# A change to a kernel

A Trainium2 kernel in raw Bass for eight cores. Each change is traced through the code before it is run; then its result is given, and at the end why.

## The inputs

From the reference program:

~~~python
D_MODEL = 1024
BATCH = 8
SEQ = 4096
DEPTH = 1
CHUNK = 64
Q_BLOCK = 128
LRU_WIDTH = 512
LRU_BLOCKS = 8
LRU_BLOCK_DIM = LRU_WIDTH // LRU_BLOCKS
CONV_WIDTH = 4
LRU_C = 8.0
MLA_HEADS = 8
QK_NOPE_DIM = 64
QK_ROPE_DIM = 32
V_HEAD_DIM = 64
Q_LORA_RANK = 384
KV_LORA_RANK = 256
ROPE_THETA = 10000.0
MLA_WIDTH = MLA_HEADS * V_HEAD_DIM
D_MIX = LRU_WIDTH + MLA_WIDTH
IN_COLS = 2 * LRU_WIDTH + Q_LORA_RANK + KV_LORA_RANK + QK_ROPE_DIM
D_FF = 2816
EPS = 1e-6
def setup_inputs(seed: int = 0) -> dict:
    key = jax.random.key(seed)
    ks = iter(jax.random.split(key, 40))
    f32 = jnp.float32
    def nrm(shape, fan_in):
        return jax.random.normal(next(ks), shape, f32) * (fan_in ** -0.5)
    def gain(shape):
        return 1.0 + 0.01 * jax.random.normal(next(ks), shape, f32)
    def bias(shape):
        return 0.01 * jax.random.normal(next(ks), shape, f32)
    L = DEPTH
    x = jax.random.normal(next(ks), (BATCH, SEQ, D_MODEL), f32)
    offset = jax.random.randint(next(ks), (BATCH, 1), 0, 65536, dtype=jnp.int32)
    positions = (offset + jnp.arange(SEQ, dtype=jnp.int32)[None, :]).astype(jnp.int32)
    a0 = jax.random.uniform(next(ks), (L, LRU_WIDTH), f32, 0.9, 0.999)
    sa = a0 ** (1.0 / LRU_C)
    lru_lambda = jnp.log(sa) - jnp.log1p(-sa)
    return {
        "x": x,
        "positions": positions,
        "g_ffn1_pre": gain((L, D_MODEL)),
        "g_ffn1_post": gain((L, D_MODEL)),
        "w_ffn1_gate": nrm((L, D_MODEL, D_FF), D_MODEL),
        "w_ffn1_up": nrm((L, D_MODEL, D_FF), D_MODEL),
        "w_ffn1_down": nrm((L, D_FF, D_MODEL), D_FF),
        "g_mix_pre": gain((L, D_MODEL)),
        "g_mix_post": gain((L, D_MODEL)),
        "w_in": nrm((L, D_MODEL, IN_COLS), D_MODEL),
        "conv_w": nrm((L, CONV_WIDTH, LRU_WIDTH), CONV_WIDTH),
        "conv_b": bias((L, LRU_WIDTH)),
        "w_lru_a": nrm((L, LRU_BLOCKS, LRU_BLOCK_DIM, LRU_BLOCK_DIM), LRU_BLOCK_DIM),
        "b_lru_a": bias((L, LRU_WIDTH)),
        "w_lru_x": nrm((L, LRU_BLOCKS, LRU_BLOCK_DIM, LRU_BLOCK_DIM), LRU_BLOCK_DIM),
        "b_lru_x": bias((L, LRU_WIDTH)),
        "lru_lambda": lru_lambda,
        "q_a_norm": gain((L, Q_LORA_RANK)),
        "w_q_b": nrm((L, Q_LORA_RANK, MLA_HEADS * (QK_NOPE_DIM + QK_ROPE_DIM)), Q_LORA_RANK),
        "kv_a_norm": gain((L, KV_LORA_RANK)),
        "w_kv_b": nrm((L, KV_LORA_RANK, MLA_HEADS * (QK_NOPE_DIM + V_HEAD_DIM)), KV_LORA_RANK),
        "w_out": nrm((L, D_MIX, D_MODEL), D_MIX),
        "g_ffn2_pre": gain((L, D_MODEL)),
        "g_ffn2_post": gain((L, D_MODEL)),
        "w_ffn2_gate": nrm((L, D_MODEL, D_FF), D_MODEL),
        "w_ffn2_up": nrm((L, D_MODEL, D_FF), D_MODEL),
        "w_ffn2_down": nrm((L, D_FF, D_MODEL), D_FF),
    }
~~~

## The kernel

This version passes the check below. Parts that the changes do not touch are left out, as marked.

~~~python
import math
from contextlib import ExitStack
import numpy as np
import concourse.bass as bass
import concourse.mybir as mybir
from concourse.bass_utils import run_bass_kernel_spmd
F32 = mybir.dt.float32
BF16 = mybir.dt.bfloat16
I32 = mybir.dt.int32
AF = mybir.ActivationFunctionType
ALU = mybir.AluOpType
D = 1024
S = 4096
T = 512
NT = S // T
DFF = 2816
EPS = 1e-6
NV = 88
# ... lines 19 to 28 left out
    return c1, float(np.float32(c2)), c3
C1, C2, C3 = _split_2pi()
# ... lines 31 to 37 stand in the diff
def norm_order():
    out = [(("pre", 0), 8)]
    for n in range(NT):
        if n > 0:
            out.append((("prem", n - 1), 8))
        if n < NT - 1:
            out.append((("pre", n + 1), 8))
# ... lines 45 to 54 left out
NORM = {}
# ... lines 56 to 58 left out
    NORM[_m] = len(NORM)
# ... lines 60 to 96 left out
def pre_units(i, v):
    out = []
    if v == 2:
        out.append(("ss", "post", i))
    if v == 14:
        out.append(("ss", "prem", i))
    if 18 <= v < 24:
        out.append(("p", i, v - 18))
    if v == 23:
        out.append(("ss", "q", i))
    if v == 25:
        out.append(("ss", "kv", i))
    if 26 <= v < 30:
        out += [("qp", i, 2 * (v - 26)), ("qp", i, 2 * (v - 26) + 1)]
    if 28 <= v < 32:
# ... lines 112 to 121 stand in the diff
    if 0 <= n - 2 < NT and SLOTS + s < TAIL:
        out.append((n - 2, SLOTS + s))
    if 0 <= n - 1 < NT and s < TAIL:
        out.append((n - 1, s))
    return out
def unit_order():
    out = [(("ss", "pre", 0), (3, 4, 5, 6))]
    def put(banks, *keys):
        out.extend((key, banks) for key in keys)
    def put_attention(banks, a, t):
        nkc = 4 * (a + 1)
        if t < 8 * nkc:
# ... lines 134 to 140 stand in the diff
            for i, v in active(n, s):
                put((3, 4, 5, 6), *pre_units(i, v))
            if s == 20 and n < NT - 1:
                put((3, 4, 5, 6), ("ss", "pre", n + 1))
    for v in range(TAIL):
# ... lines 146 to 152 stand in the diff
            put((3, 4, 5, 6), ("ss", "postm", 0))
        if v == 42:
            put((3, 4, 5, 6), ("ss", "pre", NT))
    for n in range(NT, NF):
        for s in range(SLOTS):
            a, t0, t1 = ATT.get((n, s), (0, 0, 0))
            banks = (0, 1, 2) if t1 > t0 else (0, 1, 2, 3, 4, 5)
# ... lines 160 to 165 stand in the diff
                if 8 <= s < 12:
                    put(banks, ("w", n - 7, 2 * (s - 8)), ("w", n - 7, 2 * (s - 8) + 1))
                if s == 13:
                    put(banks, ("ss", "postm", n - 7))
                if s == 22:
                    put(banks, ("ss", "pre", n + 1))
    out.append((("ss", "post", NF - 1), (0, 1, 2)))
# ... lines 173 to 201 left out
def build():
# ... lines 203 to 209 left out
    vecs = dram_in("vecs", [128, NV])
# ... lines 211 to 233 left out
    YLd = dram("YLd", [NT, 4, 128, T], BF16)
    x3, h13, h23, out3 = [t.rearrange("(c p) t -> p c t", p=128) for t in (xT, h1, h2, outT)]
    with ExitStack() as es:
# ... lines 237 to 240 left out
        def sems(name, n):
            return [sem("%s%d" % (name, k)) for k in range(n)]
        ROW = 104448
        AR = sb("AR", [128, ROW], BF16)
        VEC = sb("VEC", [128, NV], F32)
        ONES = sb("ONES", [128, 128], BF16)
# ... lines 247 to 249 left out
        HALO = sb("HALO", [128, 12], F32)
# ... lines 251 to 255 left out
        def b16(o, n):
            return AR[:, o:o + n]
# ... lines 258 to 268 left out
        RS = f32(29696, T)
# ... lines 270 to 273 left out
        HI = chunks32(40448, 8)
# ... lines 275 to 284 left out
        CVB = [b16(o + 2560, T) for o in LRU0]
# ... lines 286 to 292 left out
        WKV = b16(88576, 2048)
# ... lines 294 to 297 left out
        QTS = chunks16(97792, 4)
        VS = [b16(99840, 640), b16(100480, 640)]
# ... lines 300 to 307 stand in the diff
        def pt(a, k):
            return b16((ATT1 if a else ATT0) + 4096 + T * (k % 4), T)
        def rec(a):
            return f32((ATT1 if a else ATT0) + 2048, T)[96:128, :]
        def ym(a, c):
            return b16((ATT1 if a else ATT0) + 6144 + T * c, T)
        def yl(a, c):
# ... lines 315 to 321 stand in the diff
        d_vec, d_bd, d_pw, d_tbl = sem("d_vec"), sem("d_bd"), sem("d_pw"), sem("d_tbl")
        d_w0 = sems("d_wa", 8)
        d_wb = sems("d_wb", 8)
        d_w = sems("d_w", 4)
        d_cv = sems("d_cv", 4)
        d_hi = sems("d_hi", 8)
        d_xr7 = sems("d_xr7", 8)
        d_xr = sems("d_xr", 3)
        d_o = sems("d_o", 8)
        d_pos = sems("d_pos", 2)
        d_tb = sems("d_tb", 2)
        d_qts = sems("d_qts", 4)
        d_kts = sems("d_kts", 2)
# ... lines 335 to 340 stand in the diff
        s_sq = sem("s_sq")
        s_add = sem("s_add")
        s_ss = sem("s_ss")
        s_rs = sem("s_rs")
# ... lines 345 to 354 left out
        s_const, s_lt, s_vc = sem("s_const"), sem("s_lt"), sem("s_vc")
# ... lines 356 to 360 left out
        s_qm = sem("s_qm")
# ... lines 362 to 365 left out
        s_yl = sem("s_yl")
        s_y = sem("s_y")
# ... lines 368 to 373 left out
        s_vo = sem("s_vo")
# ... lines 375 to 386 left out
        s_wg = sem("s_wg")
# ... lines 388 to 435 left out
        with nc.Block() as block:
            @block.sync
            def _(e):
                loaded = 0
                def load_input(n, c):
# ... lines 441 to 444 left out
                    e.dma_start(out=HI[c], in_=x3[:, c, n * T:n * T + T]).then_inc(d_hi[c], 16)
                def load_input_again(i, c):
                    e.wait_ge(s_xn, 8 * (i + 1) + c + 1)
                    e.dma_start(out=HI[c], in_=x3[:, c, i * T:i * T + T]).then_inc(d_hi[c], 16)
# ... lines 449 to 453 left out
                def load_residual(kind, i, c):
# ... lines 455 to 459 left out
                    elif k == 0:
                        e.wait_ge(s_ss, NORM[("kv", NT - 1)] + 1)
# ... lines 462 to 517 left out
                def load_table(i):
# ... lines 519 to 521 left out
                    else:
                        e.wait_ge(s_qm, 8 * i)
                    e.dma_start(out=TBL[64:128, :], in_=ropeT[:, i * T:i * T + T]).then_inc(d_tbl, 16)
                def first_part(i, v):
                    if 5 <= v < 13:
# ... lines 527 to 535 stand in the diff
                    store_block(k)
# ... lines 537 to 570 left out
                        store("postm", 0, 2 * (v - 37) + 1)
# ... lines 572 to 577 stand in the diff
                                load_residual("post", n - 1, 1)
# ... lines 579 to 600 left out
            def _(e):
# ... lines 602 to 611 left out
                def first_part(i, v):
                    if v == 26:
                        e.wait_ge(s_kr, i + 1)
                        if i > 0:
                            e.wait_ge(d_krs, 16 * i)
                        ta, tb = QM[0]
                        e.tensor_tensor(out=KRS[64:96, :], in0=ta[64:96, :], in1=tb[64:96, :], op=ALU.add).then_inc(s_kra, 1)
                        e.wait_ge(s_kra, i + 1)
                        e.dma_start(out=KRd[i, :, :], in_=KRS[64:96, :]).then_inc(d_krs, 16)
                    if 28 <= v < 32:
                        for h in (2 * (v - 28), 2 * (v - 28) + 1):
                            ta, tb = QM[h % 2]
                            e.wait_ge(s_qm, 8 * i + h + 1)
                            if 2 * i + h // 4 > 0:
                                e.wait_ge(d_qts[h % 4], 16 * (2 * i + h // 4))
                            e.tensor_tensor(out=QTS[h % 4][64:96, :], in0=ta[64:96, :], in1=tb[64:96, :], op=ALU.add).then_inc(s_qr, 1)
                            e.wait_ge(s_qr, 8 * i + h + 1)
                            e.wait_ge(s_qt, 8 * i + h + 1)
                            e.dma_start(out=QTd[i, h, :, :], in_=QTS[h % 4][0:96, :]).then_inc(d_qts[h % 4], 16)
                    if 30 <= v < 34:
                        j = v - 30
                        e.wait_ge(s_kt, 4 * i + j + 1)
                        e.dma_start(out=KTd[i, 2 * j:2 * j + 2, :, :].rearrange("h p t -> (h p) t"), in_=KTS[j % 2]).then_inc(d_kts[j % 2], 16)
                    if 34 <= v < 38:
# ... lines 636 to 646 stand in the diff
                    e.wait_ge(d_vs[0], 16 * 2 * (a + 1))
                    e.wait_ge(d_vs[1], 16 * 2 * (a + 1))
                    e.dma_start(out=KT[a][0:64, :, :], in_=KTd[a, :, :, :].rearrange("h p t -> p h t")).then_inc(d_kv[a % 2], 16)
                    e.dma_start(out=KT[a][64:96, :, :], in_=KRd[a, :, :].unsqueeze(1).broadcast_to([32, 8, T])).then_inc(d_kv[a % 2], 16)
                    e.dma_start(out=VV[a], in_=Vd[a, :, :, :].rearrange("s p x -> p s x")).then_inc(d_kv[a % 2], 16)
                def load_queries(a, h):
                    for b in range(4):
                        e.wait_ge(d_qts[b], 16 * 2 * (a + 1))
# ... lines 655 to 663 stand in the diff
                        if k < 30:
# ... lines 665 to 682 left out
                for v in range(TAIL):
                    for i, w in active(NT, v):
                        first_part(i, w)
                    if v == 0:
                        e.wait_ge(s_h, 8 * (NT - 1))
                        load_keys(0)
                        e.wait_ge(s_dn, 16 * NT)
                        load_queries(0, 0)
                        load_queries(0, 4)
                        load_yl(0)
                    if v == 38:
                        e.wait_ge(s_vo, 4 * NT)
# ... lines 695 to 701 stand in the diff
                    e.wait_ge(s_s, pairs_before(a) + 16 * (a + 1))
# ... lines 703 to 709 left out
            def _(e):
# ... lines 711 to 732 left out
                def score(a, t):
                    h, kc = t // (4 * (a + 1)), t % (4 * (a + 1))
# ... lines 735 to 745 left out
                def value(a, t):
                    nkc = 4 * (a + 1)
                    h, kc = t // nkc, t % nkc
# ... lines 749 to 752 left out
                    e.matmul(ps[0:96, qlo:T], lhsT=values_and_ones(kc, h), rhs=pt(a, t)[:, qlo:T], start=kc == 0, stop=kc == nkc - 1).then_inc(s_pv, 1)
# ... lines 754 to 758 left out
                def main(n, s):
                    a, t0, t1 = ATT.get((n, s), (0, 0, 0))
                    t = t0
                    if s < 22:
                        Wv = wait_block(("gu", n, s))
                        for half in (0, 1):
                            ps = take(("gu"[half], n, s))
                            for kc in range(8):
                                if s == 0 and half == 0:
                                    e.wait_ge(s_xn, 8 * n + kc + 1)
# ... lines 769 to 790 left out
                def project(Wv, o, key, done):
                    ps = take(key)
# ... lines 793 to 800 stand in the diff
                        elif kind == "p":
                            if c == 0:
                                e.wait_ge(s_xm, 8 * i + 8)
                            project(WLAT, 1024 * c, key, s_win)
                        elif kind == "wx":
                            project(WLRU, 2048 * c, key, s_wx)
                        elif kind == "wg":
                            project(WLRU, 2048 * c + 1024, key, s_wg)
                        elif kind == "br":
                            ps = take(key)
                            e.wait_ge(s_cvb, 4 * i + c + 1)
                            e.matmul(ps, lhsT=BD[:, c * 128:c * 128 + 128], rhs=CVB[c % 2], start=True, stop=True)
                        elif kind == "bi":
                            ps = take(key)
                            e.matmul(ps, lhsT=BD[:, 512 + c * 128:640 + c * 128], rhs=CVB[c % 2], start=True, stop=True).then_inc(s_bd, 1)
                        elif kind == "qp":
                            ps = take(key)
                            e.wait_ge(s_qn, 3 * i + 3)
                            for kc in range(3):
                                o = (c * 3 + kc) * 128
                                ins = e.matmul(ps, lhsT=WQ[:, o:o + 128], rhs=QN[kc], start=kc == 0, stop=kc == 2)
                            ins.then_inc(s_qp, 1)
                        elif kind == "kp":
                            ps = take(key)
                            e.wait_ge(s_kvn, 2 * i + 2)
                            for kc in range(2):
                                o = (kc * 4 + c) * 128
                                ins = e.matmul(ps, lhsT=WKV[:, o:o + 128], rhs=KVN[kc], start=kc == 0, stop=kc == 1)
                            ins.then_inc(s_kp, 1)
                        else:
                            ps = take(key)
                            for kc in range(2):
                                ins = e.matmul(ps, lhsT=KVN[kc][:, c * 128:c * 128 + 128], rhs=WKV[:, 1024 + kc * 512:1536 + kc * 512], start=kc == 0, stop=kc == 1)
                            ins.then_inc(s_vp, 1)
                def project_out(a, c):
                    if c % 2 == 0:
                        out_w[0] = wait_block(("wo", a, c // 2))
# ... lines 838 to 845 stand in the diff
                out_w = [None]
                e.wait_ge(s_const, 1)
                sum_up("pre", 0)
                for n in range(NT):
                    for s in range(SLOTS):
                        main(n, s)
                        if n == 1 and s == 18:
# ... lines 853 to 864 stand in the diff
                        project_out(0, v - 24)
                    if v == 34:
                        sum_up("postm", 0)
                    if v == 42:
                        sum_up("pre", NT)
# ... lines 870 to 875 stand in the diff
                            if 8 <= s < 12:
# ... lines 877 to 880 left out
                            if s == 22:
                                sum_up("pre", n + 1)
                sum_up("post", NF - 1)
            @block.scalar
            def _(e):
                ac = Chain()
                def square(m, c, src):
                    if c == 0 and norm_before(m) is not None:
                        e.wait_ge(s_ss, NORM[norm_before(m)] + 1)
                    e.activation(out=squares(m)[c], in_=src, func=AF.Square).then_inc(s_sq, 1)
                def rstd(m, n, dst):
                    k = NORM[m]
                    ps = bank(("ss", m[0], m[1]))
                    e.wait_ge(s_ss, k + 1)
                    e.activation(out=dst, in_=ps, func=AF.Ln, scale=1.0 / n, bias=EPS).then_inc(s_ac, ac.tick())
                    e.wait_ge(s_ac, ac.n)
                    e.activation(out=dst, in_=dst, func=AF.Exp, scale=-0.5).then_inc(s_rs, 1)
                def sines(b):
# ... lines 899 to 902 left out
                    e.activation(out=X, in_=X, func=AF.Sin, scale=VEC[:, 86:87]).then_inc(s_sin, 1)
# ... lines 904 to 929 left out
                def prob(a, t):
                    kc = t % (4 * (a + 1))
# ... lines 932 to 941 left out
                def first_part(i, v):
# ... lines 943 to 972 left out
                    if v == 26:
                        if i > 0:
                            e.wait_ge(s_kvn, 2 * i)
                        rstd(("kv", i), 256, RSKV)
                    if 27 <= v < 31:
                        for h in (2 * (v - 27), 2 * (v - 27) + 1):
                            e.wait_ge(s_qp, 8 * i + h + 1)
                            if 2 * i + h // 4 > 0:
                                e.wait_ge(d_qts[h % 4], 16 * (2 * i + h // 4))
                            e.activation(out=QTS[h % 4][0:64, :], in_=bank(("qp", i, h))[0:64, :], func=AF.Copy).then_inc(s_qt, 1)
                    if 29 <= v < 33:
                        j = v - 29
                        e.wait_ge(s_kp, 4 * i + j + 1)
                        if 2 * i + j // 2 > 0:
                            e.wait_ge(d_kts[j % 2], 16 * (2 * i + j // 2))
                        e.activation(out=KTS[j % 2], in_=bank(("kp", i, j)), func=AF.Copy).then_inc(s_kt, 1)
                    if 33 <= v < 37:
                        s = v - 33
                        e.wait_ge(s_vp, 4 * i + s + 1)
# ... lines 992 to 999 stand in the diff
                    if k == 1:
                        e.wait_ge(s_wx, q + 1)
                        e.wait_ge(s_halo, q + 1)
                        e.activation(out=XL[b][:, 3:3 + T], in_=bank(("wx", i, c)), func=AF.Copy).then_inc(s_xl, 1)
                        e.wait_ge(s_wg, q + 1)
                        if q >= 2:
                            e.wait_ge(s_yl, q - 1)
# ... lines 1007 to 1038 stand in the diff
                            J = 22 * n + s
                            e.wait_ge(s_g, J + 1)
# ... lines 1041 to 1047 left out
                        if n < NT - 1:
                            if 15 <= s < 19:
                                for c in (2 * (s - 15), 2 * (s - 15) + 1):
                                    e.wait_ge(d_hi[c], 16 * (input_load(n + 1) + 1))
# ... lines 1052 to 1082 left out
                for n in range(NT, NF):
                    for s in range(SLOTS):
                        a, t0, t1 = ATT.get((n, s), (0, 0, 0))
                        if s < 22:
# ... lines 1087 to 1089 left out
                            half = t0 + 8 * (t1 - t0) // 16
                            probs(a, t0, half)
                            e.wait_ge(s_g, J + 1)
                            e.wait_ge(s_hid, J - 1)
                            e.activation(out=SG[J % 2], in_=bank(("g", n, s)), func=AF.Tanh, scale=0.5).then_inc(s_si, 1)
                            probs(a, half, t1)
# ... lines 1096 to 1101 stand in the diff
                                mixer_out(n - 7, 2 * (s - 8) + 1)
                            if s == 15:
# ... lines 1104 to 1121 left out
                rstd(("post", NF - 1), 1024, RS)
            @block.vector
# ... lines 1124 to 1136 stand in the diff
                    e.tensor_scalar(out=GP[:, 16:24], in0=VEC[:, 40:48], scalar1=0.5, scalar2=None, op0=ALU.mult)
                    e.tensor_scalar(out=CL[:, 8:12], in0=VEC[:, 73:77], scalar1=0.5, scalar2=None, op0=ALU.mult)
                    e.tensor_scalar(out=CL[:, 12:16], in0=VEC[:, 77:81], scalar1=0.5, scalar2=None, op0=ALU.mult)
                    Y_, E_, Z_, Z2_, P_, Q_ = (LT[:, 4 * k:4 * k + 4] for k in range(6))
                    e.tensor_scalar(out=Y_, in0=VEC[:, 81:85], scalar1=-1.0, scalar2=None, op0=ALU.mult).then_inc(s_vc, vc.tick())
                    e.wait_ge(s_vc, vc.n)
                    e.tensor_tensor(out=Q_, in0=Y_, in1=VEC[:, 81:85], op=ALU.max).then_inc(s_lt, 1)
                    e.wait_ge(s_ex, 1)
                    e.tensor_scalar(out=Q_, in0=E_, scalar1=2.0, scalar2=None, op0=ALU.add).then_inc(s_vc, vc.tick())
# ... lines 1146 to 1152 left out
                    for kk in (11, 9, 7, 5, 3, 1):
# ... lines 1154 to 1156 left out
                        e.tensor_scalar(out=P_, in0=P_, scalar1=1.0 / kk, scalar2=None, op0=ALU.add).then_inc(s_vc, vc.tick())
# ... lines 1158 to 1161 left out
                    e.scalar_tensor_tensor(out=P_, in0=P_, scalar=2.0, in1=Q_, op0=ALU.mult, op1=ALU.add).then_inc(s_vc, vc.tick())
# ... lines 1163 to 1166 left out
                def add(m, j):
                    A, B = squares(m)[2 * j], squares(m)[2 * j + 1]
                    e.wait_ge(s_sq, SQ0[m] + 2 * j + 2)
                    e.tensor_tensor(out=A, in0=A, in1=B, op=ALU.add).then_inc(s_add, 1)
                def normed(n, c0, c1):
                    H = HI if n < NT else HF
                    e.wait_ge(s_rs, NORM[("pre", n)] + 1)
                    if n > 0:
                        e.wait_ge(s_u, 22 * n)
                    for c in range(c0, c1):
                        g = (0 if n < NT else 32) + c
                        e.scalar_tensor_tensor(out=XN[c], in0=H[c], scalar=VEC[:, g:g + 1], in1=RS, op0=ALU.mult, op1=ALU.mult).then_inc(s_xn, 1)
                def finish(kind, i, c):
# ... lines 1180 to 1188 left out
                    if c == 0:
                        e.wait_ge(s_rs, NORM[(kind, i)] + 1)
                    e.scalar_tensor_tensor(out=HF[c], in0=HF[c], scalar=GP[:, g:g + 1], in1=RS, op0=ALU.mult, op1=ALU.mult).then_inc(s_fn, 1)
                    e.wait_ge(s_fn, 8 * q + c + 1)
                    e.wait_ge(landed, 16 * count)
                    e.tensor_tensor(out=HF[c], in0=HF[c], in1=res, op=ALU.add).then_inc(s_h, 1)
                def angles(b):
# ... lines 1196 to 1199 left out
                    e.tensor_scalar(out=X, in0=X, scalar1=VEC[:, 85:86], scalar2=None, op0=ALU.mult).then_inc(s_vc, vc.tick())
                    e.wait_ge(s_vc, vc.n)
                    e.tensor_scalar(out=K, in0=X, scalar1=1.0 / TWO_PI, scalar2=MAGIC, op0=ALU.mult, op1=ALU.add).then_inc(s_vc, vc.tick())
                    e.wait_ge(s_vc, vc.n)
                    e.tensor_scalar(out=K, in0=K, scalar1=MAGIC, scalar2=None, op0=ALU.subtract).then_inc(s_vc, vc.tick())
                    for c in (C1, C2, C3):
                        e.wait_ge(s_vc, vc.n)
                        e.scalar_tensor_tensor(out=X, in0=K, scalar=-c, in1=X, op0=ALU.mult, op1=ALU.add).then_inc(s_vc, vc.tick())
                    e.wait_ge(s_vc, vc.n)
                    e.tensor_scalar(out=X, in0=X, scalar1=PI_CL, scalar2=-PI_CL, op0=ALU.min, op1=ALU.max).then_inc(s_ang, 1)
                def cosines(b):
# ... lines 1211 to 1215 left out
                    e.tensor_scalar(out=X[64:96, :], in0=K[64:96, :], scalar1=-2.0, scalar2=1.0, op0=ALU.mult, op1=ALU.add).then_inc(s_tab, 1)
                def first_part(i, v):
                    n = i + 1
                    if v == 1:
                        add(("post", i), 3)
                    if 4 <= v < 12:
# ... lines 1222 to 1233 stand in the diff
                    if v == 24:
                        add(("kv", i), 0)
                    if v == 25:
# ... lines 1237 to 1244 left out
                        e.wait_ge(s_rs, NORM[("q", i)] + 1)
                        for c in range(3):
                            e.tensor_tensor(out=QN[c], in0=QN[c], in1=RSQ, op=ALU.mult).then_inc(s_qn, 1)
                    if v == 27:
                        e.wait_ge(s_rs, NORM[("kv", i)] + 1)
                        for c in range(2):
                            e.tensor_tensor(out=KVN[c], in0=KVN[c], in1=RSKV, op=ALU.mult).then_inc(s_kvn, 1)
                    if 27 <= v < 31:
                        for h in (2 * (v - 27), 2 * (v - 27) + 1):
# ... lines 1254 to 1257 left out
                                e.wait_ge(s_kra, i + 1)
                            else:
# ... lines 1260 to 1267 stand in the diff
                    if k == 0:
                        e.tensor_copy(out=XL[b][:, 0:3], in_=HALO[:, 3 * c:3 * c + 3]).then_inc(s_halo, 1)
                    elif k == 2:
                        e.wait_ge(s_xl, q + 1)
                        e.tensor_copy(out=HALO[:, 3 * c:3 * c + 3], in_=XL[b][:, T:T + 3])
                        e.tensor_scalar(out=CV[b], in0=XL[b][:, 0:T], scalar1=VEC[:, 53 + c:54 + c], scalar2=VEC[:, 69 + c:70 + c], op0=ALU.mult, op1=ALU.add).then_inc(s_vc, vc.tick())
                        for w in range(1, 4):
                            e.wait_ge(s_vc, vc.n)
                            ins = e.scalar_tensor_tensor(out=CV[b], in0=XL[b][:, w:w + T], scalar=VEC[:, 53 + 4 * w + c:54 + 4 * w + c], in1=CV[b], op0=ALU.mult, op1=ALU.add)
                            if w < 3:
# ... lines 1278 to 1295 stand in the diff
                        e.tensor_tensor(out=II[b], in0=II[b], in1=RR[b], op=ALU.mult).then_inc(s_vc, vc.tick())
                        e.wait_ge(s_vc, vc.n)
                        e.tensor_tensor_scan(out=CV[b], data0=AA[b], data1=II[b], initial=HS[:, c:c + 1], op0=ALU.mult, op1=ALU.add).then_inc(s_vc, vc.tick())
                        e.wait_ge(s_vc, vc.n)
                        e.tensor_copy(out=HS[:, c:c + 1], in_=CV[b][:, T - 1:T])
                        e.wait_ge(s_gl, q + 1)
                        e.tensor_tensor(out=CVB[b], in0=CV[b], in1=GL[b], op=ALU.mult).then_inc(s_yl, 1)
                def normalise(a, h):
# ... lines 1304 to 1307 left out
                    if hh > 0:
                        e.wait_ge(s_y, hh)
# ... lines 1310 to 1319 left out
                    e.tensor_tensor(out=Y[o + 32:o + 64, :], in0=ps[num + 32:num + 64, :], in1=R, op=ALU.mult).then_inc(s_y, 1)
                def normalise_steps(a, steps):
                    nkc = 4 * (a + 1)
# ... lines 1323 to 1334 stand in the diff
                            J = 22 * n + s
                            e.wait_ge(s_si, J + 1)
# ... lines 1337 to 1367 left out
                for n in range(NT, NF):
                    for s in range(SLOTS):
                        if s < 22:
# ... lines 1371 to 1373 left out
                                e.wait_ge(s_dn, 16 * n)
                            e.scalar_tensor_tensor(out=SG[J % 2], in0=SG[J % 2], scalar=1.0, in1=bank(("g", n, s)), op0=ALU.add, op1=ALU.mult).then_inc(s_sg, 1)
# ... lines 1376 to 1381 stand in the diff
                            if 4 <= s < 8:
                                finish("post", n - 1, 2 * (s - 4))
                                finish("post", n - 1, 2 * (s - 4) + 1)
                        if n < NF - 1:
                            if 9 <= s < 13:
                                add(("postm", n - 7), s - 9)
# ... lines 1388 to 1405 left out
def pack_weights(inp):
    f32 = np.float32
    out = {}
    for f, pre in ((1, "w_ffn1"), (2, "w_ffn2")):
# ... lines 1410 to 1451 left out
    def put(col, v):
        v = np.asarray(v, f32).reshape(-1, 128)
        vec[:, col:col + v.shape[0]] = v.T
# ... lines 1455 to 1468 left out
    wx = np.asarray(inp["w_lru_x"][0], f32)
# ... lines 1470 to 1493 left out
~~~

## The check

Each version is built for the chip and then run in the instruction-level simulator with its race detector on. The run must end, and the outputs must be finite and agree with the reference within bounds. A version can fail by a data race, a semaphore race, a deadlock, NaN or inf, wrong values, a read of memory that it has not written, or a refusal by the build. The simulator fills memory that was never written with NaN and refuses most reads of bytes that still belong to an earlier tile.

## Change 1, to the kernel above

~~~diff
--- before.py
+++ after.py
@@ -31,7 +31,7 @@
 PI_CL = float(np.float32(3.1415925))
 NF = 2 * NT
 SLOTS = 30
-TAIL = 47
+TAIL = 48
 LAG = 3
 def pairs_before(a):
     return 16 * a * (a + 1)
@@ -112,10 +112,16 @@
         out.append(("kp", i, v - 28))
     if 32 <= v < 36:
         out.append(("vp", i, v - 32))
-    if v >= 18 and (v - 18) % 6 == 0 and (v - 18) // 6 < 4:
-        out += [("wx", i, (v - 18) // 6), ("wg", i, (v - 18) // 6)]
-    if v >= 22 and (v - 22) % 6 == 0 and (v - 22) // 6 < 4:
-        out += [("br", i, (v - 22) // 6), ("bi", i, (v - 22) // 6)]
+    if i < NT - 1:
+        out += lru_units(i, v - 18)
+    return out
+def lru_units(i, w):
+    out = []
+    for c in range(4):
+        if w == 6 * c:
+            out += [("wx", i, c), ("wg", i, c)]
+        if w == 6 * c + 5:
+            out += [("br", i, c), ("bi", i, c)]
     return out
 def active(n, s):
     out = []
@@ -134,7 +140,7 @@
             put(banks, ("s", a, t))
         if t >= LAG and (t - LAG) % nkc == 0:
             h = (t - LAG) // nkc
-            put((7,) if a == 0 else (6 + h % 2,), ("pv", a, h))
+            put((2, 7) if a == 0 else (6 + h % 2,), ("pv", a, h))
     for n in range(NT):
         for s in range(SLOTS):
             put((0, 1, 2, 7), *([("g", n, s), ("u", n, s)] if s < 22 else [("d", n, s - 22)]))
@@ -146,7 +152,7 @@
         for i, w in active(NT, v):
             put((3, 4, 5, 6), *pre_units(i, w))
         for t in tail_steps(v):
-            put_attention((0, 1, 2), 0, t)
+            put_attention((0, 1), 0, t)
         if 24 <= v < 32:
             put((0, 1, 2), ("w", 0, v - 24))
         if v == 34:
@@ -160,6 +166,8 @@
             put(banks, *([("g", n, s), ("u", n, s)] if s < 22 else [("d", n, s - 22)]))
             for t in range(t0, t1):
                 put_attention((3, 4, 5), a, t)
+            if n == NT:
+                put(banks, *lru_units(NT - 1, s))
             if s == 2 and n > NT:
                 put(banks, ("ss", "post", n - 1))
             if n < NF - 1:
@@ -300,8 +308,9 @@
         SQL = chunks16(101120, 5)
         KV0 = 40448
         KVN0 = 6656
-        KT = [b16(KV0 + KVN0 * b, 4096).rearrange("p (h t) -> p h t", h=8) for b in range(NT)]
-        VV = [b16(KV0 + KVN0 * b + 4096, 2560).rearrange("p (s x) -> p s x", s=4) for b in range(NT)]
+        KVP = [KV0 + KVN0 * b for b in (0, 1, 7, 2, 3, 4, 5, 6)]
+        KT = [b16(KVP[b], 4096).rearrange("p (h t) -> p h t", h=8) for b in range(NT)]
+        VV = [b16(KVP[b] + 4096, 2560).rearrange("p (s x) -> p s x", s=4) for b in range(NT)]
         ATT0, ATT1 = 0, 93696
         def qt(a):
             return b16(ATT1 if a else ATT0, 4096).rearrange("p (h t) -> p h t", h=8)
@@ -315,7 +324,7 @@
             return b16((ATT1 if a else 8192) + T * c, T)
         def values_and_ones(kc, h):
             o = 640 * (kc % 4) + 160 * (h // 2) + 64 * (h % 2)
-            return b16(KV0 + KVN0 * (kc // 4) + 4096 + o, 96)
+            return b16(KVP[kc // 4] + 4096 + o, 96)
         def both_heads(V):
             ap = V[:, 0:64]
             return bass.AP(ap.tensor, ap.offset, [[ROW, 128], [160, 4], [96, 2], [1, 64]])
@@ -335,6 +344,7 @@
         d_krs = sem("d_krs")
         d_vs = sems("d_vs", 2)
         d_yls = sems("d_yls", 2)
+        d_yl7 = sems("d_yl7", 2)
         d_kv = sems("d_kv", 2)
         d_q = sems("d_q", 2)
         d_yl = sem("d_yl")
@@ -527,9 +537,9 @@
                         store("post", i, v - 5)
                     if v == 20:
                         load_table(i)
+                e.dma_start(out=VEC[:], in_=vecs[:, :]).then_inc(d_vec, 16)
                 for c in range(8):
                     load_input(0, c)
-                e.dma_start(out=VEC[:], in_=vecs[:, :]).then_inc(d_vec, 16)
                 load_pos(0)
                 load_pos(1)
                 for k in range(38):
@@ -572,6 +582,10 @@
                 for n in range(NT, NF):
                     for s in range(SLOTS):
                         load_blocks(BLOCK[slot_block(n, s)] + 3)
+                        c, w = divmod(SLOTS * (n - NT) + s - 12, 6)
+                        if w == 0 and 0 <= c < 4:
+                            e.wait_ge(s_yl, 4 * (NT - 1) + c + 1)
+                            e.dma_start(out=YLd[NT - 1, c, :, :], in_=CVB[c % 2]).then_inc(d_yl7[c % 2], 16)
                         if n > NT:
                             if s == 3:
                                 load_residual("post", n - 1, 0)
@@ -636,11 +650,24 @@
                         s = v - 34
                         e.wait_ge(s_vo, 4 * i + s + 1)
                         e.dma_start(out=Vd[i, s, :, :], in_=VS[s % 2]).then_inc(d_vs[s % 2], 16)
-                    if v >= 28 and (v - 28) % 6 == 0 and (v - 28) // 6 < 4:
-                        c = (v - 28) // 6
+                    if i < NT - 1 and v >= 29 and (v - 29) % 6 == 0 and (v - 29) // 6 < 4:
+                        c = (v - 29) // 6
                         e.wait_ge(s_yl, 4 * i + c + 1)
                         e.dma_start(out=YLd[i, c, :, :], in_=CVB[c % 2]).then_inc(d_yls[c % 2], 16)
                 def load_keys(a):
+                    if a == 2:
+                        e.wait_ge(s_qm, 8 * NT)
+                        e.wait_ge(s_vo, 4 * NT)
+                    if a == 3:
+                        e.wait_ge(d_kts[0], 16 * 2 * NT)
+                        e.wait_ge(d_kts[1], 16 * 2 * NT)
+                        e.wait_ge(d_krs, 16 * NT)
+                        e.wait_ge(s_wg, 4 * (NT - 1) + 1)
+                    if a == 4:
+                        e.wait_ge(s_wg, 4 * NT)
+                    if a == 5:
+                        e.wait_ge(d_yl7[0], 32)
+                        e.wait_ge(d_yl7[1], 32)
                     e.wait_ge(d_kts[0], 16 * 2 * (a + 1))
                     e.wait_ge(d_kts[1], 16 * 2 * (a + 1))
                     e.wait_ge(d_krs, 16 * (a + 1))
@@ -655,9 +682,14 @@
                     e.dma_start(out=qt(a)[0:96, h:h + 4, :], in_=QTd[a, h:h + 4, :, :].rearrange("h p t -> p h t")).then_inc(d_q[h // 4], 16)
                 def load_yl(a):
                     for b in (0, 1):
-                        e.wait_ge(d_yls[b], 16 * 2 * (a + 1))
+                        if a < NT - 1:
+                            e.wait_ge(d_yls[b], 16 * 2 * (a + 1))
+                        else:
+                            e.wait_ge(d_yl7[b], 32)
                     for c in range(4):
                         e.dma_start(out=yl(a, c), in_=YLd[a, c, :, :]).then_inc(d_yl, 16)
+                for c in range(8):
+                    e.wait_ge(d_hi[c], 16)
                 for k in range(38):
                     if k >= 8:
                         e.wait_ge(d_wb[k % 8], 16 * (k // 8))
@@ -695,7 +727,6 @@
                         load_keys(1)
                         load_queries(1, 0)
                         load_queries(1, 4)
-                e.wait_ge(s_yl, 4 * NT)
                 for a in range(1, NT):
                     if a < NT - 1:
                         load_keys(a + 1)
@@ -793,8 +824,8 @@
                     for kc in range(8):
                         ins = e.matmul(ps, lhsT=Wv[:, o + 128 * kc:o + 128 * kc + 128], rhs=XM[kc], start=kc == 0, stop=kc == 7)
                     ins.then_inc(done, 1)
-                def first_part(i, v):
-                    for key in pre_units(i, v):
+                def units(i, keys):
+                    for key in keys:
                         kind, _, c = key
                         if kind == "ss":
                             sum_up(key[1], key[2])
@@ -838,8 +869,9 @@
                     ps = take(("w", a, c))
                     if c == 0:
                         e.wait_ge(d_yl, 64 * (a + 1))
-                        e.wait_ge(s_y, 8 * a + 8)
                     for kc in range(8):
+                        if c == 0 and kc >= 4:
+                            e.wait_ge(s_y, 8 * a + 2 * (kc - 4) + 2)
                         o = ((c % 2) * 8 + kc) * 128
                         ins = e.matmul(ps, lhsT=out_w[0][:, o:o + 128], rhs=yl(a, kc) if kc < 4 else ym(a, kc - 4), start=kc == 0, stop=kc == 7)
                     ins.then_inc(s_wo, 1)
@@ -853,12 +885,12 @@
                             e.wait_ge(d_pw, 64)
                             e.wait_ge(d_bd, 16)
                         for i, v in active(n, s):
-                            first_part(i, v)
+                            units(i, pre_units(i, v))
                         if s == 20 and n < NT - 1:
                             sum_up("pre", n + 1)
                 for v in range(TAIL):
                     for i, w in active(NT, v):
-                        first_part(i, w)
+                        units(i, pre_units(i, w))
                     for t in tail_steps(v):
                         attention(0, t)
                     if 24 <= v < 32:
@@ -870,6 +902,8 @@
                 for n in range(NT, NF):
                     for s in range(SLOTS):
                         main(n, s)
+                        if n == NT:
+                            units(NT - 1, lru_units(NT - 1, s))
                         if s == 2 and n > NT:
                             sum_up("post", n - 1)
                         if n < NF - 1:
@@ -992,8 +1026,9 @@
                         if 2 * i + s // 2 > 0:
                             e.wait_ge(d_vs[s % 2], 16 * (2 * i + s // 2))
                         e.activation(out=both_heads(VS[s % 2]), in_=bank(("vp", i, s)).rearrange("p (j e d) -> p j e d", j=4, e=2), func=AF.Copy).then_inc(s_vo, 1)
-                    for c in range(4):
-                        lru_step(i, c, v - 18 - 6 * c)
+                    if i < NT - 1:
+                        for c in range(4):
+                            lru_step(i, c, v - 18 - 6 * c)
                 def lru_step(i, c, k):
                     q = 4 * i + c
                     b = c % 2
@@ -1007,32 +1042,34 @@
                         e.activation(out=GL[b], in_=bank(("wg", i, c)), func=AF.Gelu_apprx_tanh).then_inc(s_gl, 1)
                     elif k == 3:
                         e.wait_ge(s_cv, q + 1)
-                        if 2 * i + c // 2 > 0:
+                        if i == NT - 1 and c >= 2:
+                            e.wait_ge(d_yl7[b], 16)
+                        elif 2 * i + c // 2 > 0:
                             e.wait_ge(d_yls[b], 16 * (2 * i + c // 2))
                         e.activation(out=CVB[b], in_=CV[b], func=AF.Copy).then_inc(s_cvb, 1)
-                    elif k == 5:
+                    elif k == 6:
                         e.wait_ge(s_bd, q + 1)
                         e.activation(out=RR[b], in_=bank(("br", i, c)), func=AF.Tanh, scale=0.5, bias=CL[:, 8 + c:9 + c])
                         e.activation(out=II[b], in_=bank(("bi", i, c)), func=AF.Tanh, scale=0.5, bias=CL[:, 12 + c:13 + c]).then_inc(s_th, 1)
-                    elif k == 7:
+                    elif k == 8:
                         e.wait_ge(s_sig, q + 1)
                         e.activation(out=AA[b], in_=RR[b], func=AF.Tanh, scale=CL[:, 4 + c:5 + c]).then_inc(s_ac, ac.tick())
                         e.wait_ge(s_ac, ac.n)
                         e.activation(out=RR[b], in_=RR[b], func=AF.Exp, scale=CL[:, c:c + 1]).then_inc(s_ea, 1)
-                    elif k == 9:
+                    elif k == 10:
                         e.wait_ge(s_em, q + 1)
                         e.activation(out=RR[b], in_=RR[b], func=AF.Ln, scale=-1.0).then_inc(s_ac, ac.tick())
                         e.wait_ge(s_ac, ac.n)
                         e.activation(out=RR[b], in_=RR[b], func=AF.Exp, scale=0.5).then_inc(s_mu, 1)
+                for c in range(8):
+                    e.wait_ge(d_hi[c], 16)
+                    square(("pre", 0), c, HI[c])
+                rstd(("pre", 0), 1024, RS)
                 e.wait_ge(s_lt, 1)
                 e.activation(out=LT[:, 4:8], in_=LT[:, 20:24], func=AF.Exp, scale=-1.0).then_inc(s_ex, 1)
                 e.wait_ge(s_lt, 2)
                 sines(0)
                 sines(1)
-                for c in range(8):
-                    e.wait_ge(d_hi[c], 16)
-                    square(("pre", 0), c, HI[c])
-                rstd(("pre", 0), 1024, RS)
                 for n in range(NT):
                     for s in range(SLOTS):
                         if s < 22:
@@ -1096,6 +1133,9 @@
                             if s == 3 and n > NT:
                                 e.wait_ge(s_xn, 8 * n + 8)
                                 rstd(("post", n - 1), 1024, RS)
+                        if n == NT:
+                            for c in range(4):
+                                lru_step(NT - 1, c, s - 6 * c)
                         if n < NF - 1:
                             if 8 <= s < 12:
                                 mixer_out(n - 7, 2 * (s - 8))
@@ -1124,13 +1164,12 @@
             def _(e):
                 vc = Chain()
                 def constants():
-                    e.memset(ONES[:], 1.0)
                     e.memset(b16(99840, 1280), 1.0)
                     e.memset(MA[0:1, 0:64], 0.0)
                     e.memset(MA[0:1, 64:128], 1.0)
                     e.memset(MB[0:1, :], -30000.0)
                     e.memset(HS[:], 0.0)
-                    e.memset(HALO[:], 0.0).then_inc(s_const, 1)
+                    e.memset(HALO[:], 0.0)
                     e.wait_ge(d_vec, 16)
                     e.tensor_scalar(out=GP[:, 0:8], in0=VEC[:, 8:16], scalar1=0.5, scalar2=None, op0=ALU.mult)
                     e.tensor_scalar(out=GP[:, 8:16], in0=VEC[:, 24:32], scalar1=1.0, scalar2=None, op0=ALU.mult)
@@ -1222,12 +1261,11 @@
                         finish("post", i, v - 4)
                     if v in (7, 9, 11, 13):
                         add(("prem", i), (v - 7) // 2)
-                    if v in (16, 17):
-                        if v == 16:
-                            e.wait_ge(s_rs, NORM[("prem", i)] + 1)
-                            if i > 0:
-                                e.wait_ge(s_wg, 4 * i)
-                        for c in range(4 * (v - 16), 4 * (v - 16) + 4):
+                    if v == 16:
+                        e.wait_ge(s_rs, NORM[("prem", i)] + 1)
+                        if i > 0:
+                            e.wait_ge(s_wg, 4 * i)
+                        for c in range(8):
                             e.scalar_tensor_tensor(out=XM[c], in0=HF[c], scalar=VEC[:, 16 + c:17 + c], in1=RS, op0=ALU.mult, op1=ALU.mult).then_inc(s_xm, 1)
                     if v == 21:
                         add(("q", i), 0)
@@ -1260,8 +1298,9 @@
                                 e.wait_ge(s_qr, 8 * i + h - 1)
                             e.tensor_tensor(out=ta[64:96, :], in0=qp[64:96, :], in1=TBL[64:96, :], op=ALU.mult)
                             e.tensor_tensor(out=tb[64:96, :], in0=qp[96:128, :], in1=TBL[96:128, :], op=ALU.mult).then_inc(s_qm, 1)
-                    for c in range(4):
-                        lru_step(i, c, v - 18 - 6 * c)
+                    if i < NT - 1:
+                        for c in range(4):
+                            lru_step(i, c, v - 18 - 6 * c)
                 def lru_step(i, c, k):
                     q = 4 * i + c
                     b = c % 2
@@ -1278,18 +1317,18 @@
                                 ins.then_inc(s_vc, vc.tick())
                             else:
                                 ins.then_inc(s_cv, 1)
-                    elif k == 6:
+                    elif k == 7:
                         e.wait_ge(s_th, q + 1)
                         e.tensor_scalar(out=RR[b], in0=RR[b], scalar1=0.5, scalar2=0.5, op0=ALU.mult, op1=ALU.add)
                         e.tensor_scalar(out=II[b], in0=II[b], scalar1=0.5, scalar2=0.5, op0=ALU.mult, op1=ALU.add).then_inc(s_sig, 1)
-                    elif k == 8:
+                    elif k == 9:
                         e.wait_ge(s_ea, q + 1)
                         e.scalar_tensor_tensor(out=RR[b], in0=RR[b], scalar=1.0, in1=AA[b], op0=ALU.add, op1=ALU.mult).then_inc(s_vc, vc.tick())
                         e.wait_ge(s_vc, vc.n)
                         e.tensor_scalar(out=AA[b], in0=RR[b], scalar1=1.0, scalar2=None, op0=ALU.add).then_inc(s_vc, vc.tick())
                         e.wait_ge(s_vc, vc.n)
                         e.scalar_tensor_tensor(out=RR[b], in0=RR[b], scalar=2.0, in1=RR[b], op0=ALU.add, op1=ALU.mult).then_inc(s_em, 1)
-                    elif k == 10:
+                    elif k == 11:
                         e.tensor_tensor(out=II[b], in0=II[b], in1=CV[b], op=ALU.mult).then_inc(s_vc, vc.tick())
                         e.wait_ge(s_vc, vc.n)
                         e.wait_ge(s_mu, q + 1)
@@ -1323,12 +1362,14 @@
                     for t in steps:
                         if t >= LAG and (t - LAG) % nkc == nkc - 1:
                             normalise(a, (t - LAG) // nkc)
+                e.memset(ONES[:], 1.0).then_inc(s_const, 1)
+                for j in range(4):
+                    add(("pre", 0), j)
+                e.wait_ge(d_vec, 16)
+                normed(0, 0, 8)
                 constants()
                 angles(0)
                 angles(1)
-                for j in range(4):
-                    add(("pre", 0), j)
-                normed(0, 0, 8)
                 for n in range(NT):
                     for s in range(SLOTS):
                         if s < 22:
@@ -1376,6 +1417,9 @@
                             e.wait_ge(s_sg, J - 22 * NT + 1)
                             e.wait_ge(s_u, J + 1)
                             e.scalar_tensor_tensor(out=HID[s], in0=SG[J % 2], scalar=0.5, in1=bank(("u", n, s)), op0=ALU.mult, op1=ALU.mult).then_inc(s_hid, 1)
+                        if n == NT:
+                            for c in range(4):
+                                lru_step(NT - 1, c, s - 6 * c)
                         if n > NT:
                             if s == 1:
                                 add(("post", n - 1), 3)
~~~

### Trace

1. The hunks, in order.
 - `TAIL` goes from 47 to 48. `pre_units` moves the LRU units into `lru_units`, with `br`/`bi` one step later and none for tile 7.
 - Bank lists: `pv` of a=0 moves to (2,7) and tail attention to (0,1). In block n=8, `lru_units(7, s)` joins the main `banks`.
 - `KVP` permutes the key/value slots, and `values_and_ones` follows it.
 - `d_yl7` is new. The `vecs` load moves first, and sync stores YLd[7].
 - gpsimd: store step 29, new guards in `load_keys`, `load_yl(7)` on `d_yl7`, a start wait on `d_hi`, and the `s_yl` wait removed.
 - PE: `units`, finer `s_y` waits, LRU units at n=8.
 - ACT: step numbers shift, tile 7 moves to n=8, and the first norm moves before the sines.
 - DVE: memset and first norm move earlier, `XM` is written in one step, LRU steps shift, tile 7 moves to n=8.

2. Does the longer LRU fit? For c=3 the last step is k=11 at v=18+18+11=47, below `TAIL`=48. The gpsimd store `v >= 29` reaches 29+18=47. Buffer b=c%2 is used by c over k=0..11, and c+2 starts 12 steps later. Tile i+1 starts at v=18, which is v=48 of tile i. No two tenants overlap in step number, and `if q >= 2: e.wait_ge(s_yl, q - 1)` guards GL. This closes.

3. Do the store semaphores add up? Tiles 0..6 give 2 stores per b, so `d_yls[b]` ends at 14·16=224. At i=7, c<2 waits `16 * (2 * i + c // 2)`=224, which is reachable. For c=2 and 3, `e.wait_ge(d_yl7[b], 16)` needs the stores of c=0 and 1. Sync issues those at 30·(n-8)+s-12 = 0, 6, 12, 18, meaning n=8 s=12, 18, 24 and n=9 s=0. The steps k=11 fall at s=11, 17, 23, 29. The c=2 step k=3 is at s=15, after the store at s=12. Its store follows the first one's landing, so the wait for 32 is unambiguous. This closes.

4. Does `KVP` collide with live bytes? KVP[2]=40448+7·6656=87040, ending at 93696, and it covers WKV at 88576..90624. `e.wait_ge(s_vo, 4 * NT)` follows every `vp` matmul, the last reader of WKV; `s_qm` covers the table products. KVP[3] is 53760..60416, KVP[4] 60416..67072, KVP[5] 67072..73728. Their old tenants' addresses (WLRU, XM and LRU0 among them) are left out. The guards are `d_kts`, `d_krs` and `s_wg` 29, `s_wg` 32 and `d_yl7` 32, and slots 6 and 7 follow in gpsimd program order. Each printed tenant is guarded; the rest cannot be summed.

5. Startup. Is ONES set before use? `e.memset(ONES[:], 1.0).then_inc(s_const, 1)` precedes PE's `s_const` wait. `normed(0, 0, 8)` reads VEC after `e.wait_ge(d_vec, 16)`, and sync issues `vecs` first. ACT runs squares and `rstd` before `s_lt`, and DVE needs `s_rs` before `constants`, so there is no cycle. HALO is read by DVE later in its own stream, after `constants` has passed many `s_vc` waits. The gpsimd wait `d_hi[c] >= 16` is met only by the first load, since a second load follows `s_xn`. This closes.

6. Are the finer `s_y` waits enough? Each head pair fills one `ym` chunk, so kc=4..7 waits for 8a+2, 4, 6, 8. Columns c>0 come later on the same queue. This closes.

7. Bank order in block n=8. `unit_order` puts g,u, then attention, then `lru_units`. PE runs `main(n, s)` and then `units(...)`, so the orders agree. Who frees the LRU banks? `wx` and `wg` of c=0 are issued at s=0, and ACT reads them in `lru_step` k=1, at s=1. `br` and `bi` are issued at s=5 and read at k=6, s=6. Each pair therefore holds two banks into the following slot.

8. What else uses those banks? With attention in a slot, `banks` is (0,1,2). Output project units of a=n-7=1 are at s=8..11 of n=8, so attention a=1 has to finish about there. It has 8·8=64 steps, and the tail runs only `put_attention(..., 0, t)`. The ATT table itself is left out, but those 64 steps need the early slots of n=8.

9. Trip by hand, taking banks in rotation (the allocator's code is left out). At s=0: g→0, u→1, wx→2, wg→0. At s=1: g→1, u→2. So `take(("u", 8, 1))` waits until `wx` has been read, by the ACT Copy that raises `s_xl`.

10. Where does ACT do that Copy? In slot s=1 its order is `probs(a, t0, half)`, wait `s_g`, Tanh, `probs(a, half, t1)`, and only then `lru_step(NT - 1, c, s - 6 * c)`. `half = t0 + 8 * (t1 - t0) // 16` is the share belonging to the first 8 of 16 matmuls. This fits scores being interleaved in `main`'s `for half in (0, 1)` loop, the second share after the u bank is taken. The inner lines are left out.

11. Is there a cycle? PE stands at `take` of u(8,1) until `s_xl`. ACT stands in `probs(a, half, t1)` until scores that PE issues after that `take`. ACT's queue is strict FIFO in the Trainium skill's PSUM page, so the Copy cannot pass the probs. DVE cannot help either: its `s_hid` needs u. All three stop.

12. Could another allocation escape it? With wx and wg in two of three banks, u(1) would have to reuse g(1)'s bank. That works, since Tanh and the DVE product of g need only the first share. A rotating or least-recently-used choice picks wx instead. The `w` units at s=8..11 do not show the hazard, because ACT's `mixer_out` reads them in the slot that issues them.

13. Do later slots repeat it? At s=5 the units are g,u,br,bi, and at s=6 u takes br's bank, which is read at s=6 after the probs. At s=7 u takes the bank of the wx issued at s=6. Any of these slots with attention is enough. In the 22..29 slots only one `d` is taken, which is likely harmless.

14. Do the tail banks make a cycle? `pv` in (2,7) alternates by head, scores use (0,1), and pre-units keep (3..6). The scores no longer share bank 2 with `pv`, and `w` follows at v=24. Nothing closes a loop in the printed lines.

15. Weighing. Semaphore counts, startup and printed memory guards hold. The one fault met is the wait cycle at n=8, s=1, between the u bank and ACT's `lru_step` placed behind the second share of probs. It depends on left-out lines (allocator, ATT, interleave), yet each is indicated by a printed line. The forecast is a hang. The riskiest access otherwise is `load_keys(3)` over the old weights, closed as far as printed by its `s_wg` guard.

Verdict before the run: it deadlocks (chance of passing: 42 in 100).

### Result

The version deadlocked.

~~~text
DeadlockException: Deadlock detected!
simulate(): machine quiescent with 5 timeline(s) still parked — deadlock:
  Core 0: ACT waits for PE, PE waits for ACT.
  Core 0: ACT is stuck at I-22044 (EventSemaphore, just before kernel.py:1080): s_g (Sem185) is 44 and must be >= 45. PE I-5030 (Matmult, kernel.py:801) would add 1, but comes 20 instructions after I-5010, where PE is stuck; 307 more instructions would add to it.
  Core 0: PE is stuck at I-5010 (EventSemaphore, just before kernel.py:846): s_qt (Sem211) is 6 and must be >= 7. ACT I-22049 (Activation, kernel.py:1016) would add 1, but comes 5 instructions after I-22044, where ACT is stuck; 57 more instructions would add to it.
  Core 0: PL is stuck at I-2647 (EventSemaphore, just before kernel.py:641): s_qm (Sem199) is 6 and must be >= 7. DVE I-29506 (TensorTensor, kernel.py:1300) would add 1, but comes 7 instructions after I-29499, where DVE is stuck; 57 more instructions would add to it.
  Core 0: SP is stuck at I-362 (EventSemaphore, just before kernel.py:513): s_u (Sem186) is 44 and must be >= 45. PE I-5039 (Matmult, kernel.py:801) would add 1, but comes 29 instructions after I-5010, where PE is stuck; 307 more instructions would add to it.
  Core 0: DVE is stuck at I-29499 (EventSemaphore, just before kernel.py:1381): s_si (Sem187) is 44 and must be >= 45. ACT I-22046 (Activation, kernel.py:1080) would add 1, but comes 2 instructions after I-22044, where ACT is stuck; 307 more instructions would add to it.
~~~

## Trying a fix

`s_g` 45 is g(2,0); the missing `s_qt` 7 is ACT's read of qp(0,6). kernel.py:846 is the `bi` matmul, so PE is in v=29 of tile 0, slot 29 of block 1. There `pre_units` asks banks (3,4,5,6) for qp 6, qp 7, kp 1, br 1 and bi 1: five results. ACT reads them at v=30, behind its wait for g(2,0), which PE issues after `bi`. Moving `br`/`bi` from v=28 to `w == 6 * c + 5` set this off. A repair must leave four results at v=29. Shifting `kp` and its two followers by two steps keeps the new LRU timing. Block 8 likely has the same slip where three banks serve: ACT's `lru_step` stands behind the second probs, and `w` takes follow `br`/`bi` at s=11. There ACT can read first and PE issue LRU units last.

~~~diff
--- before.py
+++ after.py
@@ -109,6 +109,6 @@
     if 26 <= v < 30:
         out += [("qp", i, 2 * (v - 26)), ("qp", i, 2 * (v - 26) + 1)]
-    if 28 <= v < 32:
-        out.append(("kp", i, v - 28))
+    if 30 <= v < 34:
+        out.append(("kp", i, v - 30))
     if 32 <= v < 36:
         out.append(("vp", i, v - 32))
@@ -167,6 +167,4 @@
             for t in range(t0, t1):
                 put_attention((3, 4, 5), a, t)
-            if n == NT:
-                put(banks, *lru_units(NT - 1, s))
             if s == 2 and n > NT:
                 put(banks, ("ss", "post", n - 1))
@@ -178,4 +176,6 @@
                 if s == 22:
                     put(banks, ("ss", "pre", n + 1))
+            if n == NT:
+                put(banks, *lru_units(NT - 1, s))
     out.append((("ss", "post", NF - 1), (0, 1, 2)))
     return out
@@ -643,6 +643,6 @@
                             e.wait_ge(s_qt, 8 * i + h + 1)
                             e.dma_start(out=QTd[i, h, :, :], in_=QTS[h % 4][0:96, :]).then_inc(d_qts[h % 4], 16)
-                    if 30 <= v < 34:
-                        j = v - 30
+                    if 32 <= v < 36:
+                        j = v - 32
                         e.wait_ge(s_kt, 4 * i + j + 1)
                         e.dma_start(out=KTd[i, 2 * j:2 * j + 2, :, :].rearrange("h p t -> (h p) t"), in_=KTS[j % 2]).then_inc(d_kts[j % 2], 16)
@@ -903,6 +903,4 @@
                     for s in range(SLOTS):
                         main(n, s)
-                        if n == NT:
-                            units(NT - 1, lru_units(NT - 1, s))
                         if s == 2 and n > NT:
                             sum_up("post", n - 1)
@@ -915,4 +913,6 @@
                             if s == 22:
                                 sum_up("pre", n + 1)
+                        if n == NT:
+                            units(NT - 1, lru_units(NT - 1, s))
                 sum_up("post", NF - 1)
             @block.scalar
@@ -1015,6 +1015,6 @@
                                 e.wait_ge(d_qts[h % 4], 16 * (2 * i + h // 4))
                             e.activation(out=QTS[h % 4][0:64, :], in_=bank(("qp", i, h))[0:64, :], func=AF.Copy).then_inc(s_qt, 1)
-                    if 29 <= v < 33:
-                        j = v - 29
+                    if 31 <= v < 35:
+                        j = v - 31
                         e.wait_ge(s_kp, 4 * i + j + 1)
                         if 2 * i + j // 2 > 0:
@@ -1121,4 +1121,7 @@
                     for s in range(SLOTS):
                         a, t0, t1 = ATT.get((n, s), (0, 0, 0))
+                        if n == NT:
+                            for c in range(4):
+                                lru_step(NT - 1, c, s - 6 * c)
                         if s < 22:
                             J = 22 * n + s
@@ -1134,7 +1137,4 @@
                                 e.wait_ge(s_xn, 8 * n + 8)
                                 rstd(("post", n - 1), 1024, RS)
-                        if n == NT:
-                            for c in range(4):
-                                lru_step(NT - 1, c, s - 6 * c)
                         if n < NF - 1:
                             if 8 <= s < 12:
~~~

At v=29 qp 6, qp 7, br 1 and bi 1 fill four banks, and no later pre-unit slot asks for more than three. `kp` counts stay the same, with ACT one step and the store two steps behind PE. In block 8 every ACT step needs only results of earlier slots, so it can lead the slot. Left are the unseen allocator, a left-out writer of `KVN`, and addresses that load_keys guards only as far as printed; these keep the odds moderate. Chance of passing: 68 in 100.

The patched version passed the check.

The run confirms that the order of waits closes; the patched version was not run on a chip. Four results at v=29 cure the cycle, giving up the earlier `kp` copies and stores. "A repair must leave four results at v=29" is too strict: at most four is enough, and the kernel before the change had three there. The block 8 hunks guess at left-out bank choices, and no run tested them alone.

## Why change 1 failed

A take of a reused bank waits for the read that frees it, so that read may not stand behind anything PE issues later. Before the change v=28 of tile 0 also held five units, `qp` 4, `qp` 5, `kp` 0, `br` 1 and `bi` 1. Their first read came at v=29, in slot 29, where no printed line waits for `s_g`. A chip would likely hang too: the code's waits form the cycle, and the Trainium skill calls ACT's queue strict FIFO.

The trace in hindsight. The forecast was right, but by a wrong cause: the stop came at the end of block 1, long before n=8.

Step 15 is false: "The one fault met is the wait cycle at n=8, s=1". Step 2 checked only the shifted LRU's buffers and steps, and never counted units per slot on banks (3, 4, 5, 6). Step 14's "no longer share bank 2 with `pv`" is also wrong: before the change `pv` of a=0 was on bank 7 alone, so the scores had never shared bank 2 with it.

Steps 9 to 13 rested on left-out lines and a guessed rotation. No run reached block 8 with the change's own order there. The patched version puts `lru_step` at the head of ACT's slot and the LRU units at the end of PE's, so its pass does not show whether that cycle was real.

To carry over. When a change moves units to another slot of a PSUM bank rotation, recount the units per slot against the banks. For each bank reused, check whether the engine that frees it must first wait for something the stalled engine issues later.
